# A change to a kernel

A Trainium2 kernel in Tile. Each change is traced through the code before it is run; then its result is given, and at the end why.

## The reference

~~~python
import math
import jax, jax.numpy as jnp
from jax import lax
import numpy as np
D_MODEL = 2048
BATCH = 1
SEQ = 256
DEPTH = 2
N_MIXERS = 2
N_CONV_LAYERS = (DEPTH + 1) // 2
N_SB_LAYERS = DEPTH // 2
N_HEADS = 16
HEAD_DIM = D_MODEL // N_HEADS
CONV_WIDTH = 31
FFN_CONV_WIDTH = 3
D_FF = 5632
BLOCK_Q = 128
RMS_EPS = 1e-6
LN_EPS = 1e-5
kernel_name = "hybrid_conformer_stickbreaking_convffn_adaln"
def rms_norm(x, g):
    xf = x.astype(jnp.float32)
    y = xf * lax.rsqrt(jnp.mean(xf * xf, axis=-1, keepdims=True) + RMS_EPS)
    return (y * g.astype(jnp.float32)).astype(x.dtype)
def layer_norm(x, g, b):
    xf = x.astype(jnp.float32)
    mu = jnp.mean(xf, axis=-1, keepdims=True)
    var = jnp.mean(jnp.square(xf - mu), axis=-1, keepdims=True)
    y = (xf - mu) * lax.rsqrt(var + LN_EPS)
    return (y * g.astype(jnp.float32) + b.astype(jnp.float32)).astype(x.dtype)
def ada_ln(c, w, b):
    mod = jax.nn.silu(c) @ w + b
    shift, scale, gate = jnp.split(mod, 3, axis=-1)
    return shift[:, None, :], scale[:, None, :], gate[:, None, :]
def causal_depthwise_conv(x, w, b):
    width, ch = w.shape
    y = lax.conv_general_dilated(
        x, w[:, None, :].astype(x.dtype), window_strides=(1,),
        padding=[(width - 1, 0)], dimension_numbers=('NWC', 'WIO', 'NWC'),
        feature_group_count=ch)
    return y + b
def conformer_conv_module(h, pw1_w, pw1_b, dw_w, dw_b, ln_g, ln_b, pw2_w, pw2_b):
    u = h @ pw1_w + pw1_b
    val, gt = jnp.split(u, 2, axis=-1)
    u = val * jax.nn.sigmoid(gt)
    u = causal_depthwise_conv(u, dw_w, dw_b)
    u = jax.nn.silu(layer_norm(u, ln_g, ln_b))
    return u @ pw2_w + pw2_b
def stick_breaking_attention(q, k, v):
    bsz, nh, t_len, dh = q.shape
    n_blk = t_len // BLOCK_Q
    scale = 1.0 / math.sqrt(dh)
    qb = q.reshape(bsz, nh, n_blk, BLOCK_Q, dh).transpose(2, 0, 1, 3, 4)
    kpos = jnp.arange(t_len)
    def one_block(args):
        qi, blk = args
        z = jnp.einsum('bhqd,bhkd->bhqk', qi, k).astype(jnp.float32) * scale
        qpos = blk * BLOCK_Q + jnp.arange(BLOCK_Q)
        mask = kpos[None, :] < qpos[:, None]
        log_beta = jax.nn.log_sigmoid(z)
        log_keep = jnp.where(mask, jax.nn.log_sigmoid(-z), 0.0)
        after = lax.cumsum(log_keep, axis=3, reverse=True) - log_keep
        a = jnp.where(mask, jnp.exp(log_beta + after), 0.0)
        return jnp.einsum('bhqk,bhkd->bhqd', a.astype(v.dtype), v)
    out = lax.map(one_block, (qb, jnp.arange(n_blk)))
    return out.transpose(1, 2, 0, 3, 4).reshape(bsz, nh, t_len, dh)
def stick_breaking_mixer(h, qkv_w, o_w):
    bsz, t_len, d = h.shape
    qkv = (h @ qkv_w).reshape(bsz, t_len, 3, N_HEADS, HEAD_DIM)
    qkv = qkv.transpose(2, 0, 3, 1, 4)
    o = stick_breaking_attention(qkv[0], qkv[1], qkv[2])
    o = o.transpose(0, 2, 1, 3).reshape(bsz, t_len, d)
    return o @ o_w
def conv_ffn(h, up_w, dw_w, dw_b, down_w):
    u = causal_depthwise_conv(h @ up_w, dw_w, dw_b)
    gt, val = jnp.split(u, 2, axis=-1)
    return (jax.nn.silu(gt) * val) @ down_w
def setup_inputs(seed: int = 0) -> dict:
    key = jax.random.key(seed)
    ks = jax.random.split(key, 24)
    D, F = D_MODEL, D_FF
    nrm = jax.random.normal
    f32 = jnp.float32
    return {
        'x': nrm(ks[0], (BATCH, SEQ, D), f32),
        'c': nrm(ks[1], (BATCH, D), f32),
        'mix_norm_g': 1.0 + 0.01 * nrm(ks[2], (DEPTH, D), f32),
        'mix_mod_w': nrm(ks[3], (DEPTH, D, 3 * D), f32) * (0.5 * D ** -0.5),
        'mix_mod_b': 0.01 * nrm(ks[4], (DEPTH, 3 * D), f32),
        'cv_pw1_w': nrm(ks[5], (N_CONV_LAYERS, D, 2 * D), f32) * D ** -0.5,
        'cv_pw1_b': 0.01 * nrm(ks[6], (N_CONV_LAYERS, 2 * D), f32),
        'cv_dw_w': nrm(ks[7], (N_CONV_LAYERS, CONV_WIDTH, D), f32) * CONV_WIDTH ** -0.5,
        'cv_dw_b': 0.01 * nrm(ks[8], (N_CONV_LAYERS, D), f32),
        'cv_ln_g': 1.0 + 0.01 * nrm(ks[9], (N_CONV_LAYERS, D), f32),
        'cv_ln_b': 0.01 * nrm(ks[10], (N_CONV_LAYERS, D), f32),
        'cv_pw2_w': nrm(ks[11], (N_CONV_LAYERS, D, D), f32) * D ** -0.5,
        'cv_pw2_b': 0.01 * nrm(ks[12], (N_CONV_LAYERS, D), f32),
        'sb_qkv_w': nrm(ks[13], (N_SB_LAYERS, D, 3 * D), f32) * D ** -0.5,
        'sb_o_w': nrm(ks[14], (N_SB_LAYERS, D, D), f32) * D ** -0.5,
        'ffn_norm_g': 1.0 + 0.01 * nrm(ks[15], (DEPTH, D), f32),
        'ffn_mod_w': nrm(ks[16], (DEPTH, D, 3 * D), f32) * (0.5 * D ** -0.5),
        'ffn_mod_b': 0.01 * nrm(ks[17], (DEPTH, 3 * D), f32),
        'ffn_up_w': nrm(ks[18], (DEPTH, D, 2 * F), f32) * D ** -0.5,
        'ffn_dw_w': nrm(ks[19], (DEPTH, FFN_CONV_WIDTH, 2 * F), f32) * FFN_CONV_WIDTH ** -0.5,
        'ffn_dw_b': 0.01 * nrm(ks[20], (DEPTH, 2 * F), f32),
        'ffn_down_w': nrm(ks[21], (DEPTH, F, D), f32) * F ** -0.5,
        'final_norm_g': 1.0 + 0.01 * nrm(ks[22], (D,), f32),
    }
def reference(x, c, mix_norm_g, mix_mod_w, mix_mod_b, cv_pw1_w, cv_pw1_b, cv_dw_w,
              cv_dw_b, cv_ln_g, cv_ln_b, cv_pw2_w, cv_pw2_b, sb_qkv_w, sb_o_w,
              ffn_norm_g, ffn_mod_w, ffn_mod_b, ffn_up_w, ffn_dw_w, ffn_dw_b,
              ffn_down_w, final_norm_g):
    for i in range(DEPTH):
        j = i // N_MIXERS
        shift, scale, gate = ada_ln(c, mix_mod_w[i], mix_mod_b[i])
        h = rms_norm(x, mix_norm_g[i]) * (1.0 + scale) + shift
        if i % N_MIXERS == 0:
            y = conformer_conv_module(h, cv_pw1_w[j], cv_pw1_b[j], cv_dw_w[j], cv_dw_b[j],
                                      cv_ln_g[j], cv_ln_b[j], cv_pw2_w[j], cv_pw2_b[j])
        else:
            y = stick_breaking_mixer(h, sb_qkv_w[j], sb_o_w[j])
        x = x + gate * y
        shift, scale, gate = ada_ln(c, ffn_mod_w[i], ffn_mod_b[i])
        h = rms_norm(x, ffn_norm_g[i]) * (1.0 + scale) + shift
        x = x + gate * conv_ffn(h, ffn_up_w[i], ffn_dw_w[i], ffn_dw_b[i], ffn_down_w[i])
    return rms_norm(x, final_norm_g)
_drawn_inputs = setup_inputs
def setup_inputs(seed=0):
    import zlib
    import numpy as np
    out = dict(_drawn_inputs(seed))
    spreads = {}
    factors = {'mix_norm_g': 8.0,
     'mix_mod_b': 5.209,
     'cv_pw1_b': 8.0,
     'cv_dw_b': 8.0,
     'cv_ln_g': 8.0,
     'cv_ln_b': 21.606,
     'cv_pw2_b': 8.0,
     'ffn_norm_g': 8.0,
     'ffn_mod_b': 5.09,
     'ffn_dw_b': 8.0,
     'final_norm_g': 32.481}
    for name, (base, spread) in spreads.items():
        noise = np.random.default_rng([zlib.crc32(name.encode()), seed]).standard_normal(out[name].shape)
        drawn = base * np.exp(spread * noise) if base else spread * noise
        out[name] = __import__('jax').numpy.asarray(drawn.astype(out[name].dtype))
    for name, factor in factors.items():
        out[name] = (out[name] * factor).astype(out[name].dtype)
    return out
~~~

## The kernel

This version passes the check below. Parts that the changes do not touch are left out, as marked.

~~~python
import math
from contextlib import ExitStack
import numpy as np
import concourse.bass as bass
import concourse.tile as tile
from concourse import mybir
from concourse._compat import with_exitstack
F32 = mybir.dt.float32
F32R = mybir.dt.float32r
AF = mybir.ActivationFunctionType
ALU = mybir.AluOpType
PSUM = bass.MemoryType.PSUM
P = 128
PB = 8
PW = PB * P
RMS_EPS = 1e-6
LN_EPS = 1e-5
# ... lines 18 to 36 stand in the diff
PRIORITY = 100
def plan(nbs, kts, first, stagger=4):
    seq = []
    if first > 1:
        head, nbs = nbs[:first], nbs[first:]
        s = min(stagger, len(kts) // 2)
        seq += [(n, k) for k in kts[:len(kts) - s] for n in head]
        seq += [(n, k) for n in head for k in kts[len(kts) - s:]]
    return seq + [(n, k) for n in nbs for k in kts]
class Cfg:
    def __init__(self, D, T, H, F, CW, FW):
        self.D, self.T, self.H, self.F, self.CW, self.FW = D, T, H, F, CW, FW
        KD = self.KD = D // P
        KF = self.KF = F // P
        self.GH = 4
        self.rows0 = min(ROWS, KD // 4)
# ... lines 53 to 73 left out
        pl["pw2"] = plan(kd, kd, 8)
        self.halves = [list(range(KF // 2)), list(range(KF // 2, KF))]
        for i in range(2):
            for h, js in enumerate(self.halves):
                up = [n for j in js for n in (j, j + KF)]
                if h == 0:
                    pl[f"up{i}0a"] = plan(up[:FIRST], kd, FIRST, STAGGER)
                    pl[f"up{i}0b"] = plan(up[FIRST:], kd, 2, STAGGER)
                else:
                    pl[f"up{i}1a"] = plan(up[:2], kd, 1)
                    pl[f"up{i}1b"] = plan(up[2:], kd, 1)
                pl[f"down{i}{h}"] = plan(kd, js, 4)
        GH = self.GH
        for g in range(H // GH):
            hs = list(range(g * GH, (g + 1) * GH))
            qk = [n for h in hs for n in (h, H + h)]
            pl[f"qk{g}a"] = plan(qk[:FIRST], kd, FIRST if g == 0 else 1, STAGGER)
            pl[f"qk{g}b"] = plan(qk[FIRST:], kd, 1)
# ... lines 92 to 94 left out
        order = ["pw1", "pw2", "up00a", "up00b", "up01a", "down00", "up01b", "down01"]
        for g in range(H // GH):
            order += [f"qk{g}a", f"v{g}"] if g == 0 else [f"v{g}", f"qk{g}a"]
            order.append(f"qk{g}b")
        self.order = order + ["o", "up10a", "up10b", "up11a", "down10", "up11b", "down11"]
@with_exitstack
def hybrid_trunk(ctx: ExitStack, tc: tile.TileContext, cfg: Cfg, io: dict):
    nc = tc.nc
    D, T, H = cfg.D, cfg.T, cfg.H
    KD, KF, CW, FW = cfg.KD, cfg.KF, cfg.CW, cfg.FW
    NT = T // P
    SC = 1.0 / math.sqrt(D // H)
    const = ctx.enter_context(tc.tile_pool(name="const", bufs=1))
    xpool = ctx.enter_context(tc.tile_pool(name="xpool", bufs=1))
    hpool = ctx.enter_context(tc.tile_pool(name="hpool", bufs=1))
    raw_pool = ctx.enter_context(tc.tile_pool(name="raw", bufs=6))
    w_pool = ctx.enter_context(tc.tile_pool(name="wsplit", bufs=4))
    tmp = ctx.enter_context(tc.tile_pool(name="tmp", bufs=2))
    mpool = ctx.enter_context(tc.tile_pool(name="mpool", bufs=3))
    acc = ctx.enter_context(tc.tile_pool(name="acc", bufs=5, space=PSUM))
    aux = ctx.enter_context(tc.tile_pool(name="aux", bufs=1, space=PSUM))
# ... lines 116 to 119 left out
    def psum_b():
        return aux.tile([P, 512], F32, name="auxb", bufs=2)
    def t256(name="t", bufs=6):
        return tmp.tile([P, T], F32, name=name, bufs=bufs)
    xall = xpool.tile([P, KD * T], F32, name="x")
    xs = [xall[:, k * T:(k + 1) * T] for k in range(KD)]
# ... lines 126 to 142 left out
    cpar = {}
    def pc(name, i0=0, n=None):
        if name in cfg.ccols:
            t, (a, b) = cpar["t"], cfg.ccols[name]
# ... lines 147 to 151 left out
    pace = {"rate": 0.0, "credit": 0.0, "side": 0.0, "steps": 0.0, "heads": 2}
    def advance(gens, k):
        for g in list(gens[:k]):
            if next(g, "end") == "end":
                gens.remove(g)
    def tick():
        pace["steps"] += pace["side"]
        while pace["steps"] >= 1.0:
            pace["steps"] -= 1.0
            advance(side, pace["heads"])
        pace["credit"] += pace["rate"]
        while pace["credit"] >= 1.0:
            pace["credit"] -= 1.0
            advance(fill, 1)
# ... lines 166 to 174 left out
    def drain(gens):
        while gens:
# ... lines 177 to 182 left out
    def load_next():
# ... lines 184 to 188 left out
        raws.append((blocks, v, n))
    def split_next(later=False):
        blocks, v, n = raws[len(parts)]
        if stream[len(parts)][0] == "pw1":
            parts.append((blocks, v, None))
# ... lines 194 to 197 left out
        parts.append((blocks, wh, wl))
# ... lines 199 to 203 left out
    def pieces(name):
        for i in range(-(-len(cfg.plans[name]) // PB)):
# ... lines 206 to 208 left out
            while len(raws) < min(len(stream), at + 1 + look["load"]):
                load_next()
            while len(parts) < min(len(stream), at + 1 + look["split"]):
                split_next()
            yield parts[at]
    def set_rate(name):
        for stem, rate in RATES.items():
            if name.startswith(stem):
                pace["rate"], pace["credit"] = rate
    def gemm(name, xh, xl, done, after=None, width=None, halves=0, ready=None, quiet=0,
             banks=()):
        set_rate(name)
        left, ps, paired, banks = {}, {}, [], list(banks)
        todo = -(-len(cfg.plans[name]) // PB)
        for nb, _ in cfg.plans[name]:
            left[nb] = left.get(nb, 0) + 1
        for blocks, wh, wl in pieces(name):
            for b, (nb, kt) in enumerate(blocks):
                while ready and not ready(kt):
                    advance(side, pace["heads"])
                first = nb not in ps
                if first and len(ps) < halves:
                    first = not paired
                    bank = psum_acc() if first else paired.pop()
                    ps[nb] = bank[:, 0:T] if first else bank[:, T:2 * T]
                    if first:
                        paired.append(bank)
                elif first:
                    ps[nb] = (banks.pop(0) if banks else psum_acc)()[:, :width or T]
                o = ps[nb]
                left[nb] -= 1
                c = slice(b * P, (b + 1) * P)
                nc.tensor.matmul(o, wh[:, c], xh[kt], start=first, stop=False, skip_group_check=halves > 0)
                nc.tensor.matmul(o, wh[:, c], xl[kt], start=False, stop=False, skip_group_check=halves > 0)
                nc.tensor.matmul(o, wl[:, c], xh[kt], start=False, stop=left[nb] == 0, skip_group_check=halves > 0)
                if left[nb] == 0:
                    with tc.high_priority(offset=PRIORITY):
                        done(nb, ps[nb])
            todo -= 1
            if todo < quiet:
                pace["rate"] = 0.0
            (after or tick)()
    modv = {m: const.tile([P, 3 * KD], F32, name=f"v_{m}") for m in ("mix0", "ffn0", "mix1", "ffn1")}
    mt_at = {"mix0": list(range(2 * KD)), "ffn0": list(range(4 * cfg.rows0, KD)) + list(range(2 * KD, 3 * KD))}
    mr_at = {"mix0": list(range(2 * KD // 4, 3 * KD // 4)),
             "ffn0": list(range(cfg.rows0)) + list(range(KD // 4, 2 * KD // 4))}
    bname = {"mix0": "mix_b0", "ffn0": "ffn_b0", "mix1": "mix_b1", "ffn1": "ffn_b1"}
    gname = {"mix0": "mix_g0", "ffn0": "ffn_g0", "mix1": "mix_g1", "ffn1": "ffn_g1"}
    macc = const.tile([P, 3 * KD], F32, name="macc")
    moda, have = {}, set()
# ... lines 259 to 262 left out
    def mod_reduce(m, nb, v):
        nc.vector.tensor_tensor_reduce(out=v, in0=v, in1=csr, scale=1.0, scalar=0.0, op0=ALU.mult, op1=ALU.add,
                                       accum_out=macc[:, nb:nb + 1])
    def mod_sum(m, nb, n):
        nc.vector.tensor_tensor(modv[m][:, nb:nb + n], macc[:, nb:nb + n], pc(bname[m], nb, n), op=ALU.add)
    def mod_scale(m, k0, n):
        if m not in moda:
            moda[m] = const.tile([P, KD], F32, name="a_" + m)
        nc.vector.scalar_tensor_tensor(moda[m][:, k0:k0 + n], modv[m][:, KD + k0:KD + k0 + n], 1.0,
                                       pc(gname[m], k0, n), op0=ALU.add, op1=ALU.mult)
    def mod_part(m, part, first=0, mark=True):
        ahead = []
        for nb in range(part * KD + first, (part + 1) * KD):
            ahead.append((nb, mod_load(m, nb)))
            if len(ahead) > 1:
                mod_reduce(m, *ahead.pop(0))
            yield
        mod_reduce(m, *ahead.pop(0))
        mod_sum(m, part * KD + first, KD - first)
        if part == 1:
            mod_scale(m, 0, KD)
        if mark:
            have.add((m, part))
        yield
    def need(m, *parts):
        while not all((m, p) in have for p in parts):
            advance(fill, 1)
    def gate(m, nb):
        return modv[m][:, 2 * KD + nb:2 * KD + nb + 1]
    def h_tiles(i):
        return [hpool.tile([P, T + 2], F32R, name=f"{n}{i}") for n in ("hh", "hl")]
    def skewed(pool, kind, low, name):
        return pool.tile([P, T + 8 * SKEW[kind][low]], F32R, name=name)[:, :T]
    def split_act(t, hh, hl, bias=None):
        if bias is None:
            nc.scalar.copy(hh, t)
            nc.vector.tensor_tensor(hl, t, hh.bitcast(F32), op=ALU.subtract)
        else:
            nc.scalar.activation(hh, t, AF.Identity, bias=bias)
            nc.vector.scalar_tensor_tensor(hl, t, bias, hh.bitcast(F32), op0=ALU.add, op1=ALU.subtract)
    class Rms:
        def __init__(self):
            self.n = 0
            self.sum = tmp.tile([P, T], F32, name="sumsq", bufs=1)
        def add(self, x, engine=nc.gpsimd):
            sq = self.sum if self.n == 0 else t256()
            nc.scalar.activation(sq, x, AF.Square)
            self.n += 1
            self.last = sq
            if 1 < self.n < KD:
                engine.tensor_tensor(self.sum, self.sum, sq, op=ALU.add)
# ... lines 314 to 320 left out
    def std_of(ps, eps):
        std = t256()
        nc.scalar.activation(std, ps[:, :T], AF.Sqrt, bias=eps)
        return std
    def rstd_of(ps, eps):
        std = std_of(ps, eps)
        rs = tmp.tile([P, T], F32, name="rstd", bufs=1)
        nc.vector.reciprocal(rs, std)
        return rs
    def modulate_tile(m, kt, rs, pool=False):
        t = t256("tm" if kt >= KD - STAGGER else "t", 2 if kt >= KD - STAGGER else 6)
        hh, hl = [v[:, :T] for v in h_tiles(kt)]
        a, b = moda[m][:, kt:kt + 1], modv[m][:, kt:kt + 1]
        if pool:
            nc.gpsimd.tensor_tensor(t, xs[kt], rs, op=ALU.mult)
            nc.scalar.activation(t, t, AF.Identity, bias=b, scale=a)
            split_act(t, hh, hl)
        else:
            nc.vector.scalar_tensor_tensor(t, xs[kt], a, rs, op0=ALU.mult, op1=ALU.mult)
            split_act(t, hh, hl, bias=b)
        return hh, hl
    class Entry:
# ... lines 343 to 351 stand in the diff
            nc.vector.scalar_tensor_tensor(hl[:, :T], xs[kt], a, hh[:, :T].bitcast(F32), op0=ALU.mult, op1=ALU.subtract)
            self.raw[kt] = hh, hl
            if (self.m, 0) in have:
                self.shift()
        def shift(self):
            for kt in range(self.shifted, len(self.raw)):
                hh, hl = self.raw[kt]
                b = modv[self.m][:, kt:kt + 2]
                nc.scalar.copy(hh[:, T:], b)
                nc.vector.tensor_tensor(hl[:, T:], b, hh[:, T:].bitcast(F32), op=ALU.subtract)
            self.shifted = len(self.raw)
        def product(self, name, done, table=None):
            need(self.m, 0)
            self.shift()
            n, state = len(cfg.plans[name]), {"i": 0}
            def after():
                state["i"] += 1
                i = state["i"]
                if i >= max(1, min(2, n // PB - 1)) and self.rs is None:
                    self.rs = self.rms.rstd()
                    if table:
                        act_tables(table)
                if self.rs is not None:
                    free = KD if i * PB >= n else min(i * PB // FIRST, max(0, KD - STAGGER))
                    with tc.high_priority(offset=PRIORITY if i * PB >= n else 0):
                        for kt in range(len(self.h), free):
                            self.h[kt] = modulate_tile(self.m, kt, self.rs, pool=kt % 8 < 5)
                tick()
            def scaled(nb, ps):
                b = tmp.tile([P, 2], F32, name="bcol", bufs=4)
# ... lines 382 to 384 left out
                nc.scalar.activation(t, t, AF.Identity, bias=b[:, 0:1])
                done(nb, t)
            gemm(name, [self.raw[k][0] for k in range(KD)], [self.raw[k][1] for k in range(KD)], scaled, after=after,
                 width=T + 2)
            return [self.h[k][0] for k in range(KD)], [self.h[k][1] for k in range(KD)]
    with ExitStack() as cv:
        cpool = cv.enter_context(tc.tile_pool(name="conv", bufs=1))
        early = ExitStack()
        cpool2 = early.enter_context(tc.tile_pool(name="conv2", bufs=1))
        cpar["t"] = cpool.tile([P, cfg.nccols], F32, name="cpar")
# ... lines 395 to 398 left out
        load(io["cparams"], cpar["t"])
        rms = Rms()
        for kt in range(KD):
            rms.add(xs[kt], nc.vector)
# ... lines 403 to 406 left out
        rs = rms.rstd()
# ... lines 408 to 412 left out
        def gate_done():
            nc.vector.tensor_tensor(gb, modv["mix0"][:, 2 * KD:3 * KD], pc("pw2_b"), op=ALU.mult)
            have.add(("mix0", 2))
        def scale_done():
            mod_scale("ffn0", 0, KD)
            have.add(("ffn0", 1))
        rows_of = [("mix0", 2 * KD // 4, KD // 4, gate_done), ("ffn0", KD // 4, KD // 4, scale_done),
                   ("ffn0", 0, cfg.rows0, lambda: None)]
        row_chunks = [(m, c0 + i, k0) for m, c0, n, _ in rows_of for i in range(n) for k0 in range(0, KD, 4)]
        row_tiles, nrow = [], {"n": 0, "near": sum(map(len, ROWS_AT.values())) + ROWS_TAIL, "bias": False}
        row_ring = ["m"] * 3 + ["r"] * MORE_ROWS + ["w"] * SPLIT_ROWS
        row_homes = [row_ring[i % len(row_ring)] for i in range(nrow["near"] - 7)] + ["r"] * 4 + ["m"] * 3
        def load_rows(most=1):
# ... lines 426 to 433 stand in the diff
                src = io["mr_" + m][mr_at[m].index(c), :, k0 * 512:(k0 + 4) * 512]
                if home == "w":
                    v = [w_pool.tile([P, PW], F32R, name=x).bitcast(F32) for x in ("wh", "wl")]
                    for i in range(2):
                        load(src[:, i * PW:(i + 1) * PW], v[i])
# ... lines 439 to 444 stand in the diff
                row_tiles.append((v, home))
                nrow["n"] += 1
                most -= 1
        def mod_rows():
            later = nrow["later"] = []
            for m, c0, n, done in rows_of:
                ps = psum_a() if n else None
                for i in range(n):
                    for k0 in range(0, KD, 4):
                        v = row_tiles.pop(0)[0]
                        first, last = i == 0 and k0 == 0, i == n - 1 and k0 + 4 >= KD
                        for g in range(4):
                            nc.tensor.matmul(ps[32 * g:32 * g + 32, :], hot[:, k0 + g, 31 - i:63 - i],
                                             v[g], start=first, stop=last,
                                             tile_position=(0, 32 * g))
                        load_rows()
                        if later and (later[0][0] or nrow["bias"]):
                            later.pop(0)[1]()
                        if last:
                            rows = cpool.tile([P, 512], F32, name="rows")
                            nc.scalar.copy(rows, ps)
                        yield
                if n:
                    ps2 = psum_acc()
                    def turn(rows=rows, n=n, ps2=ps2):
                        for b in range(4):
                            nc.tensor.matmul(ps2[:, b * n:(b + 1) * n], rows[:, b * P:(b + 1) * P], sel[:, :n],
                                             start=True, stop=True)
                    def bias(m=m, c0=c0, n=n, ps2=ps2, done=done):
                        o = modv[m][:, c0 * 4:(c0 + n) * 4].rearrange("p (c b) -> p b c", b=4)
                        v = pc(bname[m], c0 * 4, n * 4).rearrange("p (c b) -> p b c", b=4)
                        nc.vector.tensor_tensor(o, ps2[:, :4 * n].rearrange("p (b c) -> p b c", b=4), v, op=ALU.add)
                        done()
                    later += [(True, turn), (False, bias)]
            while later:
                later.pop(0)[1]()
# ... lines 481 to 492 stand in the diff
        ready = {"k": 0}
        ys = [cpool.tile([P, T], F32, name=f"y{j}") for j in range(KD)]
        for kt in range(KD):
            nc.gpsimd.tensor_tensor(ys[kt], xs[kt], rs, op=ALU.mult)
        htiles = [h_tiles(kt) for kt in range(KD)]
        hf = [v[0][:, :T].bitcast(F32) for v in htiles]
        spare = [v[1] for v in htiles[:PRODUCTS]]
        homes_of_taps = [v[1][:, i:i + P].bitcast(F32) for v in htiles[PRODUCTS:] for i in (0, P)]
        ident = homes_of_taps.pop()
# ... lines 502 to 504 left out
        def start_tile():
# ... lines 506 to 512 left out
            nc.scalar.activation(hf[kt], ys[kt], AF.Identity, bias=modv["mix0"][:, kt:kt + 1],
# ... lines 514 to 523 left out
        def pw1_piece(piece):
            blocks, w, _ = piece
            for b, (nb, kt) in enumerate(blocks):
                j = nb % KD
                first = j not in banks
                if first:
                    banks[j], left[j] = (homes.pop(0) if homes else psum_acc)(), 2 * KD
                left[j] -= 1
                nc.tensor.matmul(banks[j][:, nb // KD * T:(nb // KD + 1) * T], w[:, b * P:(b + 1) * P], hf[kt],
                                 start=first, stop=left[j] == 0, skip_group_check=True)
        def gate_act(j):
            sg = t256()
            nc.scalar.activation(sg, banks[j][:, T:2 * T], AF.Sigmoid, bias=pc("pw1_b", j + KD, 1))
            return sg
        def gate_mul(j, sg):
            nc.vector.scalar_tensor_tensor(us[j % UBUFS][:, PADW:], banks.pop(j)[:, :T], pc("pw1_b", j, 1), sg,
# ... lines 540 to 546 stand in the diff
        def conv_first(j):
            if len(conv_banks) < 2:
                conv_banks.append(psum_b())
            conv_ps[j] = conv_banks[j % 2][:, j // 2 % 2 * T:(j // 2 % 2 + 1) * T]
            nc.scalar.activation(conv_ps[j], us[j % UBUFS][:, PADW:], AF.Identity, bias=pc("cdb", j, 1),
                                 scale=tap(j, PADW))
        def tap_matrix(j, i, home):
            diag[j, i] = home
            nc.scalar.activation(home, ident, AF.Copy, scale=tap(j, PADW - LATE_PE + i))
        def conv_tensor(j):
            tens_ps[j] = psum_acc()[:, :T]
            for i in range(LATE_PE):
                k = PADW - LATE_PE + i
                nc.tensor.matmul(tens_ps[j], diag.pop((j, i)), us[j % UBUFS][:, k:k + T], start=i == 0,
                                 stop=i == LATE_PE - 1)
        def conv_tap(j, k):
            nc.vector.scalar_tensor_tensor(conv_ps[j], us[j % UBUFS][:, k:k + T], tap(j, k), conv_ps[j],
                                           op0=ALU.mult, op1=ALU.add)
        prods = []
        def conv_prod(j, i):
            v = spare.pop(0) if spare else hpool.tile([P, T + 2], F32R, name=f"hl{len(prods) % PRODUCTS}")
            prods.append(v)
            pr = v[:, :T].bitcast(F32)
            nc.scalar.activation(pr, us[j % UBUFS][:, i:i + T], AF.Copy, scale=tap(j, i))
            return pr
        def conv_sum(j):
            if late_tile(j):
# ... lines 574 to 580 stand in the diff
                             tile_position=(0, 32 * g))
        def y_sum(j):
            if j == 0:
                st["y0"] = psum_acc()
            if j == M0:
                st["y1"] = psum_acc()
            if j < KD - 2:
                n, ps, end = (j, st["y0"], M0) if j < M0 else (j - M0, st["y1"], KD - 2 - M0)
                col_sum(ps, n, ys[j], n + 4 >= end)
            else:
                nc.tensor.matmul(st["y1"][:, T:2 * T], ones_d, ys[j], start=False, stop=j == KD - 1,
                                 skip_group_check=True)
        def y_sums(j):
            waiting.append(j)
            if j in (3, M0 - 1, M0 + 3) or j >= KD - 3:
                while waiting:
                    y_sum(waiting.pop(0))
        def gather_copy(name):
            st["g" + name] = t256()
            nc.scalar.copy(st["g" + name], st[name][:, :T])
        def gather(name):
            nc.tensor.matmul(st[name][:, T:2 * T], ones_q, st.pop("g" + name), start=True, stop=name == "y0",
                             skip_group_check=True)
        def first_mean():
            nc.scalar.activation(m1, st["y0"][:, T:2 * T], AF.Copy, scale=KD / M0)
            nc.vector.scalar_tensor_tensor(dm, m1, (KD - JC) / KD - 1.0, st["y0"][:, T:2 * T], op0=ALU.mult, op1=ALU.add)
# ... lines 607 to 624 left out
        for i in range(KD * HEAD // PB):
            pw1_piece(next(pw1))
            if (i + 1) % (HEAD // PB) == 0:
                start_tile()
        fill.append(mods0())
# ... lines 630 to 640 left out
        for i in range(NH, KD):
            done = min(c for c in range(KD) if upto[c] + 2 >= (i - NH + 1) * per_pair)
            if i < KD - 1:
                gates_at.setdefault(min(done + 2, i - 1), []).append(i)
        centred, squares, squared = 0, [], []
        sgs = {j: gate_act(j) for j in range(2)}
        for j in range(2):
            gate_mul(j, sgs.pop(j))
        conv_first(0)
        for _ in range(2):
            pw1_piece(next(pw1))
        for c in range(KD + 1):
            late = gates_at.get(c, [])
            squared, squares = [(j, y_square(j)) for j in squares], []
            if c < M0 + 6:
# ... lines 656 to 664 left out
            for s in range(nd):
                if s < len(taps):
                    conv_tap(*taps[s])
                while c < KD and made < min(pool_taps(c), (s + 1) * pool_taps(c) // (nd - 4) + 1):
                    pr = conv_prod(c, made)
                    if made == 1:
                        nc.gpsimd.tensor_tensor(ys[c], prev, pr, op=ALU.add)
                    elif made > 1:
                        nc.gpsimd.tensor_tensor(ys[c], ys[c], pr, op=ALU.add)
# ... lines 674 to 678 left out
                if s in (0, 7, 14)[:upto[c] - (upto[c - 1] if c else 0)]:
                    pw1_piece(next(pw1))
                if s in ROWS_AT.get(c, ()):
                    advance(fill, 1)
                if c == KD and s == 0:
                    low = split_next(later=True)
                if s == 4:
                    for j, sq in squared:
                        y_square_sum(j, sq)
                    squared = []
# ... lines 689 to 711 stand in the diff
                if s == 12:
                    for j in late:
                        sgs[j] = gate_act(j)
                if s == 15:
                    for j in late:
# ... lines 717 to 735 stand in the diff
        squared = [(KD - 2, y_square(KD - 2))]
        act_tables("sqrt_and_others")
        conv_sum(KD - 1)
        y_centre(KD - 1)
        squared.append((KD - 1, y_square(KD - 1)))
        y_sum(KD - 1)
        for j, sq in squared:
            y_square_sum(j, sq)
        nc.vector.tensor_tensor(dm, dm, st["y1"][:, T:2 * T], op=ALU.add)
        var = t256()
        nc.scalar.activation(var, dm, AF.Square)
        nc.vector.tensor_tensor(ys[0], ys[0], dm, op=ALU.subtract)
        nc.vector.tensor_tensor(var, st["sq"][:, T:2 * T], var, op=ALU.subtract)
        nc.vector.tensor_tensor(ys[1], ys[1], dm, op=ALU.subtract)
        rs = rstd_of(var, eps_l)
        act_tables("silu_and_others")
        for _ in range(ROWS_TAIL):
# ... lines 753 to 759 stand in the diff
                zt.append(t256())
                if j > 1:
                    nc.vector.tensor_tensor(ys[j], ys[j], dm, op=ALU.subtract)
                nc.vector.tensor_tensor(zt[j], ys[j], rs, op=ALU.mult)
                nc.scalar.activation(zt[j], zt[j], AF.Silu, bias=pc("ln_b", j, 1), scale=pc("ln_g", j, 1))
            if j == 1:
                low()
            if j > 0:
                zs.append([skewed(zpool, "z", n == "zl", f"{n}{j - 1}") for n in ("zh", "zl")])
                split_act(zt[j - 1], *zs[j - 1])
            if j in (1, 2, 4):
                split_next()
            if j == 3 and nrow["later"] and not nrow["later"][0][0]:
                nrow["later"].pop(0)[1]()
        look["split"] = 3
        nrow["bias"] = True
        in_order(here)
        entry = Entry("ffn0")
        def pw2_done(nb, ps):
            need("mix0", 2)
# ... lines 780 to 788 stand in the diff
        NG = KF // 2 + 1
        with ExitStack() as fs:
            gpool = fs.enter_context(tc.tile_pool(name=f"g{i}", bufs=1))
            gh, gl = [None] * KF, [None] * KF
            pend = {}
            def conv3(ps, nb):
                y = t256()
                w = lambda k: pc(f"fdw{i}", nb * FW + k, 1)
                nc.scalar.activation(y, ps[:, :T], AF.Identity, bias=pc(f"fdb{i}", nb, 1), scale=w(FW - 1))
                for k in range(FW - 1):
                    s = FW - 1 - k
                    nc.vector.scalar_tensor_tensor(y[:, s:], ps[:, :T - s], w(k), y[:, s:],
                                                   op0=ALU.mult, op1=ALU.add)
                return y
            def up_done(nb, ps):
# ... lines 804 to 807 left out
                yg, yv = pend.pop(j), pend.pop(j + KF)
# ... lines 809 to 815 left out
            def down_done(h):
                def done(nb, ps):
                    nc.vector.scalar_tensor_tensor(xs[nb], ps[:, :T], gate(m, nb), xs[nb],
                                                   op0=ALU.mult, op1=ALU.add)
                    if h == 1 and i == 0:
                        out.add(nb)
                    elif h == 1:
                        out.add(xs[nb])
                        nc.scalar.activation(xs[nb], xs[nb], AF.Copy, scale=pc("fin_g", nb, 1))
                return done
            hh, hl = entry.product(f"up{i}0a", up_done, "silu_and_others")
            gemm(f"up{i}0b", hh, hl, up_done, banks=[psum_b, psum_a])
            gemm(f"up{i}1a", hh, hl, up_done)
            need(m, 2)
            gemm(f"down{i}0", gh, gl, down_done(0))
            gemm(f"up{i}1b", hh, hl, up_done)
            act_tables("sqrt_and_others")
            gemm(f"down{i}1", gh, gl, down_done(1), quiet=QUIET)
    def mods1():
        yield from mod_part("ffn0", 2)
        for m, part in (("mix1", 1), ("mix1", 0), ("mix1", 2), ("ffn1", 1), ("ffn1", 0), ("ffn1", 2)):
            yield from mod_part(m, part)
    fill.append(mods1())
    entry1 = Entry("mix1")
    ffn(0, entry, entry1)
    pace["side"] = 1.0
    with ExitStack() as at:
        apool = at.enter_context(tc.tile_pool(name="attn", bufs=1))
        t2 = at.enter_context(tc.tile_pool(name="attn2", bufs=2))
# ... lines 845 to 848 left out
        qk, vs = {}, {}
# ... lines 850 to 853 left out
        def attention(h):
            q, k, v, vc = qk[h], qk[H + h], vs[h // GH], (h % GH) * P
            yield
# ... lines 857 to 860 left out
            e = t2.tile([P, CO], F32, name="e", bufs=3)
# ... lines 862 to 864 left out
            nc.scalar.activation(lg, e, AF.Ln, bias=one_c)
            mk = t2.tile([P, CO], F32, name="e", bufs=3)
            nc.vector.scalar_tensor_tensor(mk, z, 0.0, lg, op0=ALU.max, op1=ALU.add)
# ... lines 868 to 871 left out
            mh = t2.tile([P, CO], F32R, name="mh", bufs=1)
            ml = t2.tile([P, CO], F32R, name="ml", bufs=1)
            yield
            nc.scalar.copy(mh, mk)
            nc.vector.tensor_tensor(ml, mk, mh.bitcast(F32), op=ALU.subtract)
            yield
            yield
# ... lines 879 to 884 left out
            a = t2.tile([P, CO], F32, name="e", bufs=3)
# ... lines 886 to 889 left out
            yield
            yield
# ... lines 892 to 899 left out
        def start_head(h):
            if h in qk and H + h in qk and h // GH in vs:
                side.append(attention(h))
        def qk_done(nb, ps):
            if nb < H:
                t = t2.tile([P, T], F32, name="q", bufs=2)
                nc.scalar.activation(t, ps[:, :T], AF.Copy, scale=SC)
            else:
                t = t2.tile([P, T], F32, name="k", bufs=3)
                nc.vector.tensor_copy(t, ps[:, :T])
            qk[nb] = t
            start_head(nb % H)
        def v_product(g):
            vps = [(psum_b if g == 0 else psum_acc)() for _ in range(NT)]
# ... lines 914 to 916 left out
            for blocks, wh, wl in pieces(name):
                for k in range(len(blocks) // GH):
                    kt = blocks[k * GH][1]
                    w = slice(k * VN, (k + 1) * VN)
                    for t in range(NT):
                        xh, xl = hh[kt][:, t * P:(t + 1) * P], hl[kt][:, t * P:(t + 1) * P]
# ... lines 923 to 926 left out
                tick()
# ... lines 928 to 933 left out
        for g in range(H // GH):
            if g == 0:
                hh, hl = entry1.product("qk0a", qk_done, "natural_log_exp_and_others")
                v_product(g)
            else:
                v_product(g)
                gemm(f"qk{g}a", hh, hl, qk_done)
            gemm(f"qk{g}b", hh, hl, qk_done)
        entry = Entry("ffn1")
        def o_done(nb, ps):
            if not entry.raw:
                act_tables("sqrt_and_others")
            nc.vector.scalar_tensor_tensor(xs[nb], ps[:, :T], gate("mix1", nb), xs[nb], op0=ALU.mult, op1=ALU.add)
            entry.add(nb)
        need("mix1", 2)
        act_tables("sqrt_and_others")
        gemm("o", oh, ol, o_done, ready=lambda kt: oh[kt] is not None, quiet=QUIET)
    assert not side
    rms = Rms()
    ffn(1, entry, rms)
    drain(fill)
    std = rms.rstd(root=True)
    rs = tmp.tile([P, T], F32, name="rstd", bufs=1)
# ... lines 957 to 974 left out
    for i, (nb, kt) in enumerate(seq):
# ... lines 976 to 980 left out
def layout(inp, H):
    inp = {k: np.asarray(v) for k, v in inp.items()}
    x = inp["x"][0]
    T, D = x.shape
# ... lines 985 to 987 left out
    KD, KF = cfg.KD, cfg.KF
    par = np.zeros((P, cfg.ncols), np.float32)
    cpar = np.zeros((P, cfg.nccols), np.float32)
# ... lines 991 to 993 left out
    def cput(name, a):
        s, e = cfg.ccols[name]
        cpar[:, s:e] = a
# ... lines 997 to 1015 left out
    a = {
        "params": par,
        "cparams": cpar,
# ... lines 1019 to 1022 left out
    mats = {"pw1": inp["cv_pw1_w"][0], "pw2": inp["cv_pw2_w"][0], "o": inp["sb_o_w"][0]}
    for name, seq in cfg.plans.items():
        if name in mats:
            w = mats[name]
        elif name.startswith("up"):
            w = inp["ffn_up_w"][int(name[2])]
        elif name.startswith("down"):
# ... lines 1030 to 1034 left out
    mods = {"mix0": inp["mix_mod_w"][0], "ffn0": inp["ffn_mod_w"][0], "mix1": inp["mix_mod_w"][1],
            "ffn1": inp["ffn_mod_w"][1]}
    for m, w in mods.items():
# ... lines 1038 to 1040 left out
        elif m == "ffn0":
# ... lines 1042 to 1058 left out
def kernel(**inputs):
    import concourse.bacc as bacc
    from concourse.bass_utils import run_bass_kernel_spmd as run
# ... lines 1062 to 1066 left out
~~~

## The check

Each version is built for the chip and then run in the instruction-level simulator with its race detector on. The run must end, and the outputs must be finite and agree with the reference within bounds. A version can fail by a data race, a semaphore race, a deadlock, NaN or inf, wrong values, a read of memory that it has not written, or a refusal by the build. The simulator fills memory that was never written with NaN and refuses most reads of bytes that still belong to an earlier tile. Tile gives a tile its slot at its first write; tiles of one tag take their slots in the order in which the code first writes them, while other ready work may be reordered; a deadlock over slots is found when the kernel is built.

## Change 1, to the kernel above

~~~diff
--- before.py
+++ after.py
@@ -18,19 +18,18 @@
 FIRST = 4
 STAGGER = 2
 POOL_TAPS = 11
-LATE = 2
-LATE_POOL, LATE_PE = 7, 11
-PRODUCTS = 10
+LATE_POOL, LATE_PE = 7, 13
+PRODUCTS = 9
 SKEW = {"z": (1, 1), "g0": (1, 1), "g1": (1, 1), "o": (1, 1)}
 HEAD = 16
 UBUFS = 9
 M0 = 6
 MORE_ROWS = 4
 SPLIT_ROWS = 3
-ROWS = 2
-ROWS_AT = {**{c: (11,) for c in (2, 4, 6, 8, 10, 12)}, 13: (8, 16), 14: (8, 10, 12, 14), 15: (2, 6, 8, 11), 16: (2,)}
+ROWS = 3
+ROWS_AT = {**{c: (11,) for c in range(1, 13)}, 14: (8, 12, 16), 15: (2, 11, 13, 15)}
 ROWS_TAIL = 5
-RATES = {"pw2": (0.8, 0.0), "up": (0.25, 0.25), "down": (0.4, 0.0), "qk": (0.3, 0.0), "v": (0.3, 0.0),
+RATES = {"pw2": (1.0, 0.0), "up": (0.25, 0.25), "down": (0.4, 0.0), "qk": (0.3, 0.0), "v": (0.3, 0.0),
          "o": (0.4, 0.0), "up00a": (0.0, 0.0), "qk0a": (0.0, 0.0),
          "up00b": (0.27, -1.5), "up10a": (0.0, 0.0), "up10b": (0.25, -2.0), "v0": (0.3, -1.0)}
 QUIET = 6
@@ -343,9 +342,10 @@
         def __init__(self, m):
             self.m, self.rms, self.raw, self.h = m, Rms(), {}, {}
             self.rs, self.shifted = None, 0
-        def add(self, kt):
+        def add(self, kt, square=True):
             need(self.m, 1)
-            self.rms.add(xs[kt])
+            if square:
+                self.rms.add(xs[kt])
             a = moda[self.m][:, kt:kt + 1]
             hh, hl = h_tiles(kt)
             nc.scalar.activation(hh[:, :T], xs[kt], AF.Copy, scale=a)
@@ -426,8 +426,8 @@
             while row_chunks and most:
                 n = nrow["n"]
                 near = n < nrow["near"]
-                home = row_homes[n] if near else "m"
-                cap = {"m": 3 if near else 2, "r": MORE_ROWS, "w": SPLIT_ROWS}[home]
+                home = row_homes[n] if near else "z" if "z" in cpar and n % 3 == 0 else "m"
+                cap = {"m": 3 if near else 2, "r": MORE_ROWS, "w": SPLIT_ROWS, "z": 1}[home]
                 if sum(t[1] == home for t in row_tiles) >= cap:
                     break
                 m, c, k0 = row_chunks.pop(0)
@@ -439,6 +439,7 @@
                     v = [v[g // 2][:, g % 2 * 512:(g % 2 + 1) * 512] for g in range(4)]
                 else:
                     v = (cpool2.tile([P, 4 * 512], F32, name="mrow", bufs=MORE_ROWS) if home == "r" else
+                         cpar["z"].tile([P, 4 * 512], F32, name="zrow") if home == "z" else
                          mpool.tile([P, 4 * 512], F32, name="mraw"))
                     load(src, v)
                     v = [v[:, g * 512:(g + 1) * 512] for g in range(4)]
@@ -481,12 +482,7 @@
                 yield
         def mods0():
             part = mod_part("ffn0", 0, 4 * cfg.rows0, mark=False) if cfg.rows0 * 4 < KD else iter(())
-            for _ in mod_rows():
-                yield
-                if nrow["bias"]:
-                    nrow["steps"] = nrow.get("steps", 0) + 1
-                    if nrow["steps"] > 5 and nrow["steps"] % 3 == 0:
-                        next(part, None)
+            yield from mod_rows()
             yield from part
             have.add(("ffn0", 0))
         gb = cpool.tile([P, KD], F32, name="gb")
@@ -540,7 +536,7 @@
                                            op0=ALU.add, op1=ALU.mult)
         tap = lambda j, k: pc("cdw", j * CW + k, 1)
         conv_ps, conv_banks, tens_ps, diag = {}, [], {}, {}
-        late_tile = lambda j: j >= KD - LATE
+        late_tile = lambda j: j == KD - 1
         pool_taps = lambda j: LATE_POOL if late_tile(j) else POOL_TAPS
         def vector_taps(j):
             return list(range(pool_taps(j), PADW - LATE_PE if late_tile(j) else PADW))
@@ -574,7 +570,7 @@
                 nc.vector.tensor_tensor(ys[j], ys[j], tens_ps.pop(j), op=ALU.add)
             nc.vector.tensor_tensor(ys[j], ys[j], conv_ps.pop(j), op=ALU.add)
         st = {}
-        JC = M0 + 2
+        JC = M0 + 3
         def col_sum(ps, n, v, last):
             g = n % 4
             nc.tensor.matmul(ps[32 * g:32 * g + 32, :T], ones_d[:, 0:32], v, start=n < 4, stop=last,
@@ -689,23 +685,24 @@
                     if c == KD:
                         gather_copy("sq")
                         gather("sq")
-                if (c, s) == (M0 + 2, 12):
+                if (c, s) == (M0 + 3, 4):
                     gather_copy("y0")
                     gather("y0")
-                if (c, s) == (M0 + 3, 8):
+                if (c, s) == (M0 + 4, 16):
                     first_mean()
+                if (c, s) == (KD - 1, 12):
+                    gather_copy("y1")
+                    gather("y1")
                 if s == (3 if c < KD else 0) and c > 1:
                     conv_sum(c - 2)
                     if c - 2 >= JC:
                         y_centre(c - 2)
                         squares.append(c - 2)
                     if c == KD:
-                        gather_copy("y1")
-                        gather("y1")
                         y_sum(c - 2)
                 if s == 4 and 1 < c < KD:
                     y_sums(c - 2)
-                if s in (6, 10) and c > M0 + 3 and centred < JC:
+                if s in (6, 10) and c > M0 + 4 and centred < JC:
                     y_centre(centred, nc.gpsimd)
                     squares.append(centred)
                     centred += 1
@@ -717,19 +714,12 @@
                         gate_mul(j, sgs.pop(j))
                 if s == (16 if c + 1 in late else 11) and c + 1 < KD:
                     conv_first(c + 1)
-                if c in (KD - LATE - 4, KD - LATE - 3) and s % 3 == 2 and homes_of_taps and len(diag) < LATE_PE:
-                    tap_matrix(KD - 2, len(diag), homes_of_taps.pop(0))
-                if c == KD - 2 and s == 0:
-                    conv_tensor(KD - 2)
-                if c == KD - 2 and s == 3:
+                if c in (KD - 5, KD - 4) and s % 2 == 1 and len(diag) < LATE_PE:
+                    tap_matrix(KD - 1, len(diag), homes_of_taps.pop(0))
+                if c == KD - 2 and s == 13:
                     sg = gate_act(KD - 1)
-                if c == KD - 2 and s == 5:
+                if c == KD - 2 and s == 15:
                     gate_mul(KD - 1, sg)
-                if c == KD - 2 and 5 < s < 6 + LATE_PE:
-                    i = s - 6
-                    if i % 2 == 0:
-                        v = hpool.tile([P, T + 2], F32R, name=f"hh{i // 2}")
-                    tap_matrix(KD - 1, i, v[:, i % 2 * P:(i % 2 + 1) * P].bitcast(F32))
                 if c == KD - 2 and s == nd - 1:
                     conv_tensor(KD - 1)
         assert centred == JC and squares == [KD - 2]
@@ -753,7 +743,7 @@
             advance(fill, 1)
         assert all(home == "m" for _, home in row_tiles)
         early.close()
-        zpool = cv.enter_context(tc.tile_pool(name="z", bufs=1))
+        zpool = cpar["z"] = cv.enter_context(tc.tile_pool(name="z", bufs=1))
         zs, zt = [], []
         for j in range(KD + 1):
             if j < KD:
@@ -780,9 +770,21 @@
             t = t256()
             nc.scalar.activation(t, ps[:, :T], AF.Identity, bias=gb[:, nb:nb + 1], scale=gate("mix0", nb))
             nc.vector.tensor_tensor(xs[nb], xs[nb], t, op=ALU.add)
-            entry.add(nb)
+            entry.rms.add(xs[nb])
+            final.append(nb)
+        final = []
+        def add_final(most=2):
+            while final and most and ("ffn0", 1) in have:
+                with tc.high_priority(offset=PRIORITY):
+                    entry.add(final.pop(0), square=False)
+                most -= 1
+        def after():
+            tick()
+            add_final()
         act_tables("sqrt_and_others")
-        gemm("pw2", [z[0] for z in zs], [z[1] for z in zs], pw2_done, halves=8)
+        gemm("pw2", [z[0] for z in zs], [z[1] for z in zs], pw2_done, halves=8, after=after)
+        need("ffn0", 1)
+        add_final(KD)
         drain(fill)
     def ffn(i, entry, out):
         m = f"ffn{i}"
~~~

### Trace

1. The diff in order.
 - Constants: `LATE` goes, `LATE_PE` 13, `PRODUCTS` 9, `ROWS` 3, new `ROWS_AT`, pw2 rate 1.0.
 - `Entry.add` gains `square`.
 - `load_rows` gains home "z": tag `zrow`, [P, 2048] F32.
 - `mods0` runs `mod_rows` straight through.
 - `late_tile` is only tile 15; `JC` becomes 9.
 - In the conv loop, `gather("y0")`, `first_mean` and `gather("y1")` move, and centring starts at c > 10.
 - Tap matrices are now made only for tile 15, at c = 11 and 12 into `homes_of_taps`. The tile-14 ones and the `hh` homes go. `gate_act(15)` moves from s = 3 to s = 13 and `gate_mul(15)` from s = 5 to s = 15, both at c = 14.
 - `cpar["z"]` is the z pool. pw2 defers `entry.add` to `add_final`.

2. Tap counts. KD = 16, T = 256, CW = 31. PADW is not printed; tap PADW in `conv_first` is the last one, so PADW = 30. For tile 15: products 0..6, `vector_taps` = range(7, 17), ten taps, PE taps k = 17..29, thirteen, and tap 30 in `conv_first`. The total is 7 + 10 + 13 + 1 = 31. Tile 14 is now ordinary: 11 + 19 + 1 = 31.

3. Are there enough homes? `htiles[PRODUCTS:]` is 7 tiles, two halves each, 14, less the `ident` pop: 13 = LATE_PE. The odd s at c = 11 and 12 must give 13 calls. With nd of 19 (19 vector taps) there are nine per c, 18 in all; `len(diag) < LATE_PE` stops it at 13. `spare` is the `hl` of tiles 0..8 and the homes are those of 9..15, so they do not overlap, and `hl{len(prods) % PRODUCTS}` names only hl0..hl8. Closed, with nd's own line left out.

4. Row tiles. Rows are 4 + 4 + 3 = 11, 44 chunks. `near` = 12 + 3 + 4 + 5 = 24. Each advance pops one tile, so after 24 pops only n ≥ 24 remain, home "m" because "z" is not yet in `cpar`; the assertion holds if every listed s is reached. s = 15 at c = 15 depends on the unprinted nd. The earlier version ran s up to 16 at its own late tile 14 (`5 < s < 6 + LATE_PE`, eleven matrices), where it had only 12 vector taps, so nd is not the tap count there; reaching s = 15 at c = 15 is plausible.

5. The "z" home. `zrow` is 8 KiB per partition with one slot, and cap 1 keeps one such tile live; when n % 3 == 0 and it is taken, `load_rows` breaks and the next pop retries. `row_tiles` is refilled after each pop, so does it ever run empty? A "z" break means a "z" tile is in the list; an "m" break means two are. It does not run empty. The pool total cannot be formed from the printed lines.

6. Mean bookkeeping. y0 sums tiles 0..5, flushed at j = 5 (c = 7, s = 4); gather at (9, 4) is later, `first_mean` at (10, 16). First centring is at c = 11: s = 3 for tile 9, s = 6 and 10 for tiles 0 and 1. y1 gets 6..9 at c = 11, s = 4, when 6..8 are still raw and 9 is centred; `(KD - JC) / KD - 1.0` with JC = 9 matches seven centred tiles. `centred` goes 2, 4, 6, 8, then 9 at c = 15, and `squares` ends as [14]. The y1 gather at (15, 12) follows the flush of tile 13 at (15, 4), and tile 14 is added at c = 16 with start=False. That arithmetic agrees.

7. Who writes `us[15 % 9]` = `us[6]` before its readers? Its writer is `gate_mul(15, sg)`, now at c = 14, s = 15. Its readers are `conv_first(15)`, `conv_tensor(15)` at s = nd - 1, the products and the vector taps.
 - `conv_first(c + 1)` stands under `if s == (16 if c + 1 in late else 11) and c + 1 < KD`, unchanged. At c = 14, `late` is `gates_at.get(14, [])`.
 - `gates_at` is filled in the printed loop only `if i < KD - 1`, so 15 is not put there. If 15 were in `late`, the loop at s = 15 would pop `banks[15]` and the explicit `gate_mul(15, sg)` a second time, which would raise. So 15 is not in `late`, and `conv_first(15)` is traced at s = 11.
 - The order is then: s = 11 `conv_first(15)`, s = 13 `gate_act(15)`, s = 15 `gate_mul(15)`. Formerly the write was at s = 5, before s = 11.

8. What does the read at s = 11 get? `us` is a fixed list indexed modulo 9; `us[6]` was written by `gate_mul(6)` and used by tile 6's convolution. It is the same tile, so Tile orders the read after that old write, and the new write at s = 15 after the read. Nothing is unwritten, released or racing: the data are tile 6's gated u, finite. So `conv_ps[15]` starts as `cdb + w30 * u6` in place of `cdb + w30 * u15`.

9. Size. Tap 30, the current-time tap, is as heavy as the other 30. All 128 channels of tile 15 at all 256 positions take a wrong term: roughly sqrt(2/31), about 25% of those channels' spread. They enter the layer norm, the silu and all pw2 outputs. That is far above the rounding of a kernel which splits operands into high and low parts.

10. pw2 tail. `entry.rms.add` keeps the square; `add_final` pops nb in order, gated by `("ffn0", 1) in have`, and `need("ffn0", 1)` plus `add_final(KD)` finish it before the drain. `a = moda[...]` exists by then. `conv_tensor(15)` at s = 18 follows the gate at s = 15, so only `conv_first` is early.

11. Weighing. Certain on every schedule: the stale `us[6]` read, finite and wrong. Only possible: the pool space with `zrow`, and an unreached s at c = 15, both resting on unseen lines. The forecast is that the kernel builds, runs to the end and disagrees with the reference.

Verdict before the run: it gives wrong values (chance of passing: 4 in 100).

### Result

The version gave wrong values.

~~~text
output 0 (1, 256, 2048): relative error 1.410e-01 (under 2e-2 is asked for); farthest at (0, 1, 952): 99.01509094238281 for 0.10583753138780594
~~~

## Trying a fix

Steps 7 and 8 found it: `conv_first(15)` reads `us[6]` before `gate_mul(15)`. The 1.410e-01 error peaks at position 1, where tap 30 is one of only two taps off the padding. A repair must put the read after the write; the `late` slot, s = 16, does.

~~~diff
--- before.py
+++ after.py
@@ -713,5 +713,5 @@
                     for j in late:
                         gate_mul(j, sgs.pop(j))
-                if s == (16 if c + 1 in late else 11) and c + 1 < KD:
+                if s == (16 if c + 1 in late or c == KD - 2 else 11) and c + 1 < KD:
                     conv_first(c + 1)
                 if c in (KD - 5, KD - 4) and s % 2 == 1 and len(diag) < LATE_PE:
~~~

At c = 14 the order becomes `gate_mul(15)` at s = 15, `conv_first(15)` at s = 16, as for every tile in `late`, so tap 30 reads u15. The later gate stays. The risk is that s = 16 must be reached; the earlier version made its eleventh matrix there, so it likely is. Accumulation for tile 15 should start only at c = 15. The mean arithmetic of step 6 holds, so a second hidden error seems unlikely. Chance of passing: 88 in 100.

The patched version passed the check.

The run confirms the cause: this one condition was all that kept the version from passing, though it was not run on a chip. The patch cures the fault and keeps the later gate, giving up five slots of lead for `conv_first(15)`. A call right after `gate_mul(KD - 1, sg)`, in place of the one at s = 11, should also do (not run). "as for every tile in `late`" is too broad: s = 16 applies only when `c + 1` is in `late`. That s = 16 is reached at c = 14, and that tile 15's vector taps start after it, rested on lines that are left out. The pass shows both, since `conv_tap` and `conv_sum` need `conv_ps[15]` to exist.

## Why change 1 failed

The deciding rule comes from how Tile tracks dependences: by the order in which the code issues accesses. In a tile that has been written before, a read issued before the intended write gets the buffer's old contents. Before the change the explicit gate at s == 5 protected the read at s == 11, and a tile `c + 1` in `late`, gated at s == 15 of the same c, was read at s == 16. A chip would read the stale tile as well, since the program itself is wrong (not run).

The trace in hindsight. The forecast was right. Step 7 decided it, with steps 8 and 9 giving the stale tile and the finite error. Step 4's reach of s = 15 at c = 15 and step 10's "at s = 18" rest on `nd`, whose line is left out. Step 4's "nd is not the tap count there" also assumes that c = 14 runs tile 14's own taps, and the line that builds `taps` is not printed. Step 5 left the pool space with `zrow` open; the completed run settles that, and the assertion on `row_tiles` held. Step 9's 25% is for tile 15's channels before the layer norm, not for the output, so the measured relative error does not contradict it. The patched version's pass bears out step 6's mean arithmetic and step 10's statement that `conv_first` alone was early.

To carry over. When a change to a software-pipelined loop moves a producer to a later slot, or a reader to an earlier one, list every reader of that buffer with its slot under the unchanged conditions. In a ring of tiles that are kept and rewritten, an early read after the first lap returns an older tile's data and raises no memory error.
